# Two transformer layers: three-branch sparse attention, latent attention, gated feed-forward

A Trainium2 kernel in Tile, and a series of changes to it. Each change is traced through the code, then its result is given.

Each stage's input is held feature-major as F32R high and low parts, and `mm3` forms a weight product on TensorE from three matmuls into PSUM banks. Weights stream through `W`: raw DMAs in three slots are converted into `wh` (four slots) and `wl` (three slots), and `take` asserts that pieces are used in the order that `plan` wrote. In the latent attention, work is listed as (lag, closure) entries; `in_order` numbers the lag-0 entries and sorts every other entry to its position plus its lag. Scores and values of eight heads are then issued together with the `fills`, which prepare later heads and the output projection. Semaphores and slot waits follow from the order in which instructions and tile accesses are traced.

## The inputs

The reference program's inputs, by name, type and shape:

~~~text
x: float32 [1, 512, 1024]
a_attn_norm: float32 [1, 1024]
a_w_in: float32 [1, 1024, 2608]
a_q_norm: float32 [1, 64]
a_kcmp_norm: float32 [1, 64]
a_kslc_norm: float32 [1, 64]
a_kwin_norm: float32 [1, 64]
a_cmp_pos_k: float32 [1, 32, 64]
a_cmp_pos_v: float32 [1, 32, 64]
a_cmp_k_w1: float32 [1, 2048, 256]
a_cmp_k_b1: float32 [1, 256]
a_cmp_k_w2: float32 [1, 256, 64]
a_cmp_v_w1: float32 [1, 2048, 256]
a_cmp_v_b1: float32 [1, 256]
a_cmp_v_w2: float32 [1, 256, 64]
a_w_out: float32 [1, 1024, 1024]
kv_norm: float32 [1024]
kv_w_a: float32 [1024, 320]
kv_c_norm: float32 [256]
kv_w_b: float32 [256, 2048]
kv_k_norm: float32 [192]
b_attn_norm: float32 [1, 1024]
b_w_q_a: float32 [1, 1024, 384]
b_q_a_norm: float32 [1, 384]
b_w_q_b: float32 [1, 384, 1536]
b_q_norm: float32 [1, 192]
b_w_out: float32 [1, 1024, 1024]
ffn_norm: float32 [2, 1024]
ffn_w_gate_up: float32 [2, 1024, 5632]
ffn_w_down: float32 [2, 2816, 1024]
~~~

## The kernel

This version passes the check below. Parts that the changes do not touch are left out, as marked.

~~~python
from contextlib import ExitStack
import numpy as np
import concourse.bass as bass
import concourse.tile as tile
from concourse import mybir
F32 = mybir.dt.float32
F32R = mybir.dt.float32r
AF = mybir.ActivationFunctionType
ALU = mybir.AluOpType
PSUM = bass.MemoryType.PSUM
P = 128
T = 512
NT = T // P
D = 1024
NC = D // P
EPS = 1e-6
HEADS = 16
GROUPS = 4
DH = 64
MH = 8
NOPE = 128
ROPE = 64
QL = 384
KVL = 256
FF = 2816
NFC = FF // P
BIG = 1e33
VECS = [("at", 8), ("f0", 8), ("f1", 8), ("kv", 8), ("ba", 8), ("kvc", 2), ("qa", 3), ("kn", 1), ("qn", 1),
        ("q", 1), ("ks", 1), ("kw", 1), ("kc", 1), ("rowok", 1), ("pos_k", 16), ("pos_v", 16)]
ROWS = [("b1k", 256), ("b1v", 256), ("pek", 64), ("peq", 64)]
WRAW = 1152
WCONV = 640
ALIGN = 64
QORDER = (3, 2, 1, 0)
RAW_BUFS, HIGH_BUFS, LOW_BUFS = 3, 4, 3
HIGH_AHEAD, LOW_AHEAD = 1, 2
SPLIT = 2
NSA_BANKS = {"S": ("x", 4), "acc": ("x", 4), "pt": ("pt", 3), "pv": ("pv", 1)}
CUTS = (16, 32, 46, 60, 69, 78, 87, 92, 101, 105, 109, 111, 115, 121, 124, 126)
OUT_STEPS = (17, 32)
RES_STEP = 14
MLA_S_CHUNKS = (3, 4, 6, 7)
MLA_OUT_ORDER = [4 * d + k for kk in ((0, 1), (2,), (3,)) for d in range(4) for k in kk] + list(range(16, 32))
NSA_OUT_ORDER = [4 * d + k for kk in ((0, 1), (2, 3)) for d in range(4) for k in kk] + list(range(16, 32))
class Aligned:
    def __init__(self, pool):
        self.pool = pool
    def tile(self, shape, dtype, **kw):
        n = int(np.prod(shape[1:]))
        t = self.pool.tile([shape[0], -(-n // ALIGN) * ALIGN], dtype, **kw)[:, :n]
        if len(shape) == 2:
            return t
        names = "abcdef"[:len(shape) - 1]
        return t.rearrange(f"p ({' '.join(names)}) -> p {' '.join(names)}", **dict(zip(names, shape[1:])))
class Weights:
    def __init__(self, tc, pool):
# ... lines 57 to 63 left out
        self.conv = {}
    def raw(self, w, k0, nk, c0, n, gain=None, eng="dve"):
        ap = w[k0 * P:(k0 + nk) * P, c0:c0 + n].rearrange("(k p) n -> p k n", p=P)
        self.raws.append((ap, nk, n, None if gain is None else gain[:, k0:k0 + nk], eng))
        return len(self.raws) - 1
    def piece(self, key, r, k0, nk, c0, n):
        self.pieces.append((key, r, k0, nk, c0, n))
    def _dma(self):
        ap, nk, n, gain, eng = self.raws[self.n_dma]
        t = self.pool.tile([P, WRAW], F32, tag="wraw", name="wraw", bufs=RAW_BUFS)
# ... lines 74 to 81 left out
    def _high(self):
# ... lines 83 to 88 left out
        h = self.pool.tile([P, WCONV], F32R, tag="wh", name="wh", bufs=HIGH_BUFS)
# ... lines 90 to 97 left out
    def _low(self):
# ... lines 99 to 102 left out
        l = self.pool.tile([P, WCONV], F32R, tag="wl", name="wl", bufs=LOW_BUFS)
# ... lines 104 to 113 left out
    def prefetch(self, n_dma, n_conv=0):
        while self.n_dma < min(n_dma, len(self.raws)):
            self._dma()
        while self.n_low < n_conv:
            if self.n_high == self.n_low:
                self._high()
            self._low()
    def look(self, high, low):
        last = len(self.pieces)
        while self.n_high < min(self.n_take + high, last):
            self._high()
        while self.n_low < min(self.n_take + low, self.n_high):
            self._low()
    def take(self, key, high=HIGH_AHEAD, low=LOW_AHEAD):
        i = self.n_take
        assert self.pieces[i][0] == key, (key, self.pieces[i])
        self.look(1 + min(high, 1), 1 + low)
        self.look(1 + high, 1 + low)
        r = self.pieces[i][1]
        while self.n_dma <= min(r + 1, len(self.raws) - 1):
            self._dma()
        self.n_take += 1
        return self.conv.pop(i)
def weave(main, fill):
    j = 0
    for i, f in enumerate(main):
# ... lines 140 to 143 left out
    for f in fill[j:]:
        f()
def in_order(entries):
    out, pos = [], 0
    for lag, f in entries:
        out.append((pos + lag, f))
        if lag == 0:
            pos += 1
    return [f for _, f in sorted(out, key=lambda e: e[0])]
# ... lines 153 to 156 left out
class Kernel:
    def __init__(self, ctx, tc, a, out):
# ... lines 159 to 162 left out
        self.cst = Aligned(ctx.enter_context(tc.tile_pool(name="cst", bufs=1)))
        self.main = Aligned(ctx.enter_context(tc.tile_pool(name="main", bufs=1)))
        self.wp = Aligned(ctx.enter_context(tc.tile_pool(name="wp", bufs=1)))
# ... lines 166 to 173 left out
    def pool(self, ctx, name, space=None):
        kw = {} if space is None else {"space": space}
        pool = ctx.enter_context(self.tc.tile_pool(name=name, bufs=1, reuse_waits="tile", **kw))
        return Aligned(pool) if space is None else pool
    def xT(self, d):
        return self.res[:, d]
    def new_xhl(self, first):
        if first:
            x = self.main.tile([P, NC, T], F32R, tag="xT", name="xH")
            self.xH = [x[:, c] for c in range(NC)]
        else:
            x = [self.main.tile([P, 4, T], F32R, tag="xh" + n, name="xH") for n in "ab"]
            self.xH = [x[c // 4][:, c % 4] for c in range(NC)]
        x = self.main.tile([P, NC, T], F32R, tag="xl", name="xL")
        self.xL = [x[:, c] for c in range(NC)]
    def mm(self, out, lhsT, rhs, start, stop):
        self.nc.tensor.matmul(out, lhsT, rhs, start=start, stop=stop)
    def mm3(self, out, lh, ll, rh, rl, start, stop):
        self.mm(out, lh, rh, start, False)
        self.mm(out, lh, rl, False, False)
        self.mm(out, ll, rh, False, stop)
# ... lines 195 to 207 left out
    def consts(self):
        nc, a = self.nc, self.a
        tmp = self.main.tile([P, T], F32, tag="ssq", name="idtmp")[:, :P]
# ... lines 211 to 213 left out
        self.identr = self.cst.tile([P, P], F32R, name="ident")
        nc.vector.tensor_copy(self.identr, tmp)
        self.ident = self.identr.bitcast(F32)
        self.Dc = self.cst.tile([P, NT, 32], F32, name="Dc")
        self.mhalf = self.cst.tile([P, 32], F32, name="mhalf")
        nc.vector.memset(self.mhalf, -0.5)
        self.ones = self.cst.tile([P, P], F32, name="ones")
        nc.vector.memset(self.ones, 1.0)
        warm = self.cst.tile([P, 1], F32, name="warm")
        nc.scalar.activation(warm, self.ones[:, :1], AF.Exp)
        nv = sum(n for _, n in VECS)
        self.vec = self.cst.tile([P, nv], F32, name="vec")
# ... lines 226 to 231 left out
    def more_consts(self):
        nc, a, v = self.nc, self.a, self.v
        self.D0 = self.main.tile([P, T], F32, tag="dist", name="D0")
        nc.scalar.dma_start(self.D0, a["c_dist"])
        nc.scalar.dma_start(self.Dc, a["c_cdist"])
        self.hs = self.cst.tile([P, GROUPS, 8], F32, name="hs")
        nc.scalar.dma_start(self.hs, a["c_hscale"])
        self.gk = []
        for nm in ("ks", "kw", "kc"):
            g = self.cst.tile([P, 1], F32, name="gq" + nm)
            nc.vector.tensor_scalar(g, v[nm], v["q"], -(DH ** -0.5), op0=ALU.mult, op1=ALU.mult)
            self.gk.append(g)
        self.g_qn = self.cst.tile([P, 1], F32, name="g_qn")
        nc.vector.tensor_scalar(self.g_qn, v["qn"], -((NOPE + ROPE) ** -0.5), None, op0=ALU.mult)
    UNITS = {"ksl": (1536, 256, "dve"), "vsl": (1792, 256, "dve"), "kc": (1024, 256, "pool"),
             "vc": (1280, 256, "pool"), "kw": (2048, 256, "dve"), "vwg": (2304, 304, "dve"),
             "q0": (0, 256, "dve"), "q1": (256, 256, "pool"), "q2": (512, 256, "pool"), "q3": (768, 256, "pool")}
    LEAD = ("ksl", "q0", "vwg")
    FILL = ("vsl", "kc", "q1", "w1k", "vc", "kw", "w1v", "q2", "q3")
    def plan(self):
        a, W = self.a, self.W
        w, wo = a["a_w_in"][0], a["a_w_out"][0]
        def kcols(key, w_, K, c0, n, eng="dve", ks=2, gain=None, step=4):
            for k0 in range(0, K, step):
                nk = min(step, K - k0)
                r = W.raw(w_, k0, nk, c0, n, gain, eng)
                for k in range(0, nk, ks):
                    W.piece(key, r, k, min(ks, nk - k), 0, n)
        for u in self.LEAD + self.FILL:
# ... lines 261 to 264 left out
            else:
                kcols(u, a[f"a_cmp_{u[2:]}_w1"][0], 16, 0, 256, "dve")
        for q in range(2):
            for dd in range(NC // 2):
                if q == 0 or dd > 1:
                    kcols(f"o{q}", wo[512 * q:512 * q + 512], 4, 256 * dd, 256, "pool" if q == 0 else "dve")
                elif dd == 0:
                    rr = [W.raw(wo[512:], 0, 4, 256 * e, 256, None, "dve") for e in range(2)]
                    for k in (0, 2):
                        for r in rr:
                            W.piece("o1", r, k, 2, 0, 256)
        def ffn(layer):
            wg, wd = a["ffn_w_gate_up"][layer], a["ffn_w_down"][layer]
            for jp in range(NFC // 2):
                for up in range(2):
                    kcols(f"gu{layer}", wg, NC, FF * up + 256 * jp, 256)
            for dp in range(D // 256):
                kcols(f"dn{layer}", wd, NFC, 256 * dp, 256)
        ffn(0)
        wka, wqa = a["kv_w_a"], a["b_w_q_a"][0]
        for key, w_, n, gain in (("qa", wqa, QL, self.v["ba"]), ("kva", wka, KVL + ROPE, self.v["kv"])):
            for k0, nk in ((0, 3), (3, 3), (6, 2)):
                r = W.raw(w_, k0, nk, 0, n, gain, "dve")
                for k in range(nk):
                    W.piece(key, r, k, 1, 0, n)
        wkb, wqb, wbo = a["kv_w_b"], a["b_w_q_b"][0], a["b_w_out"][0]
        def up(key, w_, nk, n, p, eng):
            r = W.raw(w_, 0, nk, n * p, n, None, eng)
            for k in range(nk):
                W.piece(f"{key}{p}", r, k, 1, 0, n)
        def out(q, d0, d1, eng):
            for dd in range(d0, d1):
                kcols(f"bo{q}", wbo[512 * q:512 * q + 512], 4, 256 * dd, 256, eng)
        for key, p in (("qb", 0), ("kb", 0), ("qb", 1), ("kb", 1), ("qb", 2), ("kb", 2), ("qb", 3)):
            up(key, *((wkb, 2, 512) if key == "kb" else (wqb, 3, 384)), p, "dve")
        up("kb", wkb, 2, 512, 3, "pool")
        out(0, 0, 4, "dve")
        rr = [W.raw(wbo[512:], 0, 4, 256 * dd, 256, None, "dve") for dd in range(2)]
        for k in (0, 2):
            for r in rr:
                W.piece("bo1", r, k, 2, 0, 256)
        out(1, 2, 4, "dve")
        ffn(1)
    def begin_stage(self, first=False):
        self.new_xhl(first)
        self.ssq = self.main.tile([P, T], F32, name="ssq", tag="ssq")
    def finish_chunk(self, d, tmp, gain=None, tag=("qu", 2)):
        nc = self.nc
        x = self.xT(d)
        self.split(self.xH[d], self.xL[d], x, None if gain is None else gain[:, d:d + 1])
        if d == 0:
            nc.scalar.activation(self.ssq, x, AF.Square)
        else:
            sq = tmp.tile([P, T], F32, tag=tag[0], name="sq", bufs=tag[1])
# ... lines 319 to 325 left out
    def row_ss(self, ps, tmp):
        nc = self.nc
        ms = tmp.tile([P, NT], F32, tag="ms", name="ms")
# ... lines 329 to 331 left out
        r = tmp.tile([P, NT], F32, tag="rcol", name="rcol")
        nc.gpsimd.tensor_tensor(r, ms, self.mhalf[:, :NT], op=ALU.pow)
        return ms, r
    def nsa(self):
        with ExitStack() as ctx:
            sb = self.pool(ctx, "nsa_sb")
            self.ps = self.pool(ctx, "nsa_ps", PSUM)
            self.kn = [sb.tile([P, NT, 256], F32, name=f"kn{br}") for br in range(2)]
            self.V = sb.tile([P, 2, NT, GROUPS, P], F32R, name="V")
            self.sg = sb.tile([P, NT, 48], F32, name="sg")
            self.E = sb.tile([P, NT], F32, name="E")
            self.KcH = sb.tile([P, P], F32R, name="KcH")
            self.KcL = sb.tile([DH, P], F32R, name="KcL")
            self.VC = sb.tile([P, GROUPS, P], F32R, name="VC")
            self.kls = [sb.tile([P, T + 32], F32R, name=f"kl{n}") for n in range(3)]
            self.pcs = [sb.tile([P, T], F32R, name=f"pc{n}") for n in range(2)]
# ... lines 348 to 350 left out
            self.qs = sb.tile([P, HEADS, T], F32R, name="qs")
            self.osl = [sb.tile([P, 2, T], F32, name=f"osl{g}", tag=f"osl{g}") for g in range(SPLIT)]
# ... lines 353 to 357 left out
    def bank(self, kind, name, shape=(P, T), dtype=F32):
        tag, bufs = NSA_BANKS[kind]
        return self.ps.tile(list(shape), dtype, tag=tag, name=name, bufs=bufs)
    def o_parts(self, sb, g):
        if g not in self.parts:
            if g < SPLIT:
                x = self.main.tile([P, 2, 2, T], F32R, tag="xh" + "ab"[g], name="oHL")
                self.parts[g] = x[:, 0], x[:, 1]
            else:
                self.parts[g] = [sb.tile([P, 2, T], F32R, tag=tag, name="oHL", bufs=bufs)
                                 for tag, bufs in ((("pp", 2), ("pp", 2)), (("qhl", 1), ("osl0", 1)))[g - SPLIT]]
        return self.parts[g]
    def head_norm(self, tmp, bank, dst, b, hs=None):
        nc = self.nc
        v = bank.rearrange("p (h d) -> p h d", d=DH)
        ss = tmp.tile([P, 8], F32, tag="hss", name="hss", bufs=4)
        def squares():
            nc.scalar.activation(dst, v, AF.Square)
# ... lines 376 to 383 left out
        def scaled():
            nc.vector.tensor_tensor(dst, v, ss.unsqueeze(2).to_broadcast([P, 8, DH]), op=ALU.mult)
        return squares, factors, scaled
    def keys_feat(self, sb, br, g):
        nc = self.nc
        c = 32 * br
        tr = self.bank("pt", "trk")
        for t in range(NT):
            nc.tensor.transpose(tr[:DH, t * P:(t + 1) * P], self.kn[br][:, t, g * DH:(g + 1) * DH], self.ident)
        kh = sb.tile([P, T + 32], F32R, tag="kh", name="kh", bufs=3)[:, :T + c]
        kl = self.kls[self.n_kl % 3][:, :T + c]
        self.n_kl += 1
        gk = self.gk[br][:DH]
        for o in range(2):
            nc.scalar.activation(kh[64 * o:64 * o + 64, c:], tr[:DH], AF.Copy, scale=gk)
        nc.vector.scalar_tensor_tensor(kl[:DH, c:], tr[:DH], gk, kh[:DH, c:].bitcast(F32),
                                       op0=ALU.mult, op1=ALU.subtract)
        if br:
            nc.scalar.copy(kh[:, :c], self.KcH[:, 32 * g:32 * g + 32].bitcast(F32))
            nc.scalar.copy(kl[:DH, :c], self.KcL[:, 32 * g:32 * g + 32].bitcast(F32))
        self.kts[br, g] = (kh, kl)
    def score_pieces(self, sb, g, i, br):
# ... lines 406 to 410 left out
        def head(h):
            if h == 0:
                st["sums"] = sb.tile([P, 4], F32, tag="sums", name="sums", bufs=4)
                st["mins"] = sb.tile([P, 8], F32, tag="mins", name="mins", bufs=4)
                if br:
                    st["c"] = sb.tile([P, 4, 32], F32, tag="sc", name="sc", bufs=2)
                    st["cm"] = sb.tile([P, 4], F32, tag="cm", name="cm", bufs=2)
                    st["cc"] = sb.tile([P, 4], F32, tag="cc", name="cc", bufs=2)
# ... lines 419 to 422 left out
            S = []
# ... lines 424 to 445 left out
        def normed(h):
# ... lines 447 to 451 left out
            sp = st["tiles"][h]
            nc.gpsimd.tensor_scalar(sp[:, :w], sp[:, :w], r, self.sg[:, i, c:c + 1], op0=ALU.mult, op1=ALU.mult)
            self.sps[g, i, br] = st["tiles"]
        def cmp_exp():
# ... lines 456 to 458 left out
        def cmp_normed():
            c, cc = st["c"], st["cc"]
            nc.vector.tensor_reduce(cc, c, axis=mybir.AxisListType.X, op=ALU.add)
            nc.vector.reciprocal(cc, cc)
            nc.vector.tensor_tensor(cc, cc, self.sg[:, i, 12 * g:12 * g + 12:3], op=ALU.mult)
            if i == 0:
                nc.vector.tensor_scalar(cc, cc, self.v["rowok"], None, op0=ALU.mult)
            nc.vector.tensor_tensor(c, c, cc.unsqueeze(2).to_broadcast([P, 4, 32]), op=ALU.mult)
            self.sps[g, i, 2] = hl = sb.tile([P, 4, 2, 32], F32R, tag="chl", name="chl", bufs=2)
            nc.scalar.copy(hl[:, :, 0], c)
# ... lines 469 to 471 left out
    def value_pieces(self, sb, g, i, br):
# ... lines 473 to 475 left out
        tok = slice(i * P, (i + 1) * P)
        fused = g >= SPLIT
        first, last = not (fused and br), br or not fused
        short = i < 2
        def transposed(b):
            pt = self.bank("pt", "pt")
            for h in range(4):
                nc.tensor.transpose(pt[:, h * P:(h + 1) * P], self.sps[g, i, br][h][:, b * P:(b + 1) * P], self.ident)
            ph, pl = self.new_p()
            nc.scalar.copy(ph, pt)
            st[b] = pt, ph, pl
        def cmp_transposed():
# ... lines 488 to 492 left out
            nc.scalar.copy(st["c"][:64], pt[:64].bitcast(F32))
        def low(b):
            pt, ph, pl = st[b]
            nc.vector.tensor_tensor(pl, pt, ph.bitcast(F32), op=ALU.subtract)
        def product(b):
            if b == 0 and first:
                self.pv[g, i] = self.bank("pv", "pv")
            pv = self.pv[g, i]
            _, ph, pl = st.pop(b)
            v = self.V[:, br, b, g]
            start, stop = first and b == 0, last and b == n - 1
            cmp = br and b == n - 1
            if short:
                pv = pv[:DH]
                self.mm(pv, v[:, :DH], ph, start, False)
                self.mm(pv, v[:, DH:], ph, False, False)
                if cmp:
                    self.mm(pv, self.VC[:, g, :DH], st["c"], False, False)
                    self.mm(pv, self.VC[:, g, DH:], st["c"], False, False)
                self.mm(pv, v[:, :DH], pl, False, stop)
            else:
                self.mm(pv, v, ph, start, False)
                if cmp:
                    self.mm(pv, self.VC[:, g], st["c"], False, False)
                self.mm(pv, v, pl, False, stop)
        def halves():
            hi, lo = [self.pv[g, i][r * DH:(r + 1) * DH].rearrange("p (r o q) -> p r o q", o=2, q=P) for r in range(2)]
            return [(hi[:, :, o], lo[:, :, o], slice(64 * o, 64 * o + 64)) for o in range(2)]
        def low_half():
            if not short:
                st["tm"] = sb.tile([P, 2, P], F32, tag="otmp", name="otmp", bufs=1)
                for _, lo, rows in halves():
                    nc.scalar.copy(st["tm"][rows], lo)
        def summed():
            osl = None if fused else self.osl[g][:, :, tok]
            for hi, _, rows in halves():
                if not short:
                    dst = osl if not br else st["tm"]
                    nc.vector.tensor_tensor(dst[rows], hi, st["tm"][rows], op=ALU.add)
                elif not br:
                    nc.scalar.copy(osl[rows], hi)
                elif not fused:
                    nc.vector.tensor_tensor(osl[rows], hi, osl[rows], op=ALU.add)
            if br:
                oh, ol = [x[:, :, tok] for x in self.o_parts(sb, g)]
                if short and fused:
                    for hi, _, rows in halves():
                        nc.scalar.copy(oh[rows], hi)
                        nc.vector.tensor_tensor(ol[rows], hi, oh[rows].bitcast(F32), op=ALU.subtract)
                    return
                if not short and not fused:
                    nc.gpsimd.tensor_tensor(osl, osl, st["tm"], op=ALU.add)
                st["o"] = osl if not fused else st["tm"]
                nc.scalar.copy(oh, st["o"])
# ... lines 547 to 560 left out
        return body, ([low_half, summed] if last else []) + ([low_part] if br else [])
    def attend(self, steps, score, value, fills):
        prev = None
        tail = []
# ... lines 565 to 572 left out
    def nsa_attention(self, sb):
# ... lines 574 to 576 left out
        self.new_sp = lambda: sb.tile([P, T], F32, tag="sp", name="sp", bufs=8)
        late = {}
        def late_ring():
            if "p" not in late:
                late["p"] = self.main.tile([P, NC, T], F32R, tag="xl", name="pring")
                late["n"] = 0
            return late["p"]
        def new_p():
            if "on" not in late:
                pp = sb.tile([P, 2, T], F32R, tag="pp", name="pp", bufs=2)
# ... lines 587 to 604 left out
        for kv in "kv":
            w2[kv] = sb.tile([P, 2, DH], F32, name="w2" + kv, tag="w2")
            nc.sync.dma_start(w2[kv], a[f"a_cmp_{kv}_w2"][0].rearrange("(k p) n -> p k n", p=P))
        blkHL = self.main.tile([P, 2, 2, 4, P], F32R, tag="xha", name="blkHL")
        cbuf = self.main.tile([P, 2048], F32, tag="xhb", name="cbuf")
# ... lines 610 to 621 left out
        def row_scales():
            st = bank("pt", "rowst")
            ss = sb.tile([P, 8], F32, name="rowss")
# ... lines 625 to 627 left out
            ms = sb.tile([P, 8], F32, name="rowms")
            r = sb.tile([P, 8], F32, name="rowr")
            nc.vector.tensor_scalar(ms, ss, 1.0 / D, EPS, op0=ALU.mult, op1=ALU.add)
            nc.gpsimd.tensor_tensor(r, ms, self.mhalf[:, :8], op=ALU.pow)
            rneg = sb.tile([P, 4], F32, name="rneg")
# ... lines 633 to 638 left out
        def gates(t, src):
            nc.scalar.activation(self.sg[:, t], src, AF.Exp, scale=rs["neg"][:, t:t + 1])
            nc.vector.tensor_scalar(self.sg[:, t], self.sg[:, t], 1.0, None, op0=ALU.add)
            nc.vector.reciprocal(self.sg[:, t], self.sg[:, t])
        def banks(u, b):
            if u == "q0":
                return [bank("S", "acc") for _ in range(2)]
            if u == "vwg" and b == 0:
                return [bank("acc", "acc"), bank("pv", "acc")]
            return [bank("acc", "acc") for _ in range(2)]
        def projection(u):
            st = {}
            def product(k, b, t):
                if k == 0 and b == 0 and t == 0:
                    st["banks"] = banks(u, b)
                if b == 0 and t == 0:
                    st["w"] = W.take(u)
                wh, wl = st["w"]
                o = st["banks"][b][:, t * 256:t * 256 + 256]
                if u in ("kc", "vc"):
                    tok = slice(256 * b + t, 256 * b + t + 255, 2)
                else:
                    tok = slice((2 * b + t) * P, (2 * b + t + 1) * P)
                for kk in range(2):
                    c = 2 * k + kk
                    self.mm3(o, self.xH[c][:, tok], self.xL[c][:, tok], wh[:, kk], wl[:, kk],
                             c == 0 and t == 0, c == NC - 1 and t == 1)
# ... lines 666 to 681 left out
            def norm(b, k):
                return lambda: st["norm"][b][k]()
            def q_tiles():
                st["u"] = [sb.tile([P, 8, DH], F32, tag="qu", name="qu", bufs=2) for _ in range(2)]
# ... lines 686 to 693 left out
            def q_high(b, o):
                src, hi, _ = q_parts(b)[o]
                nc.scalar.copy(hi, src)
            def q_parts(b):
                g0 = 4 * int(u[1])
                qs = self.qs[:, g0:g0 + 4, 256 * b:256 * b + 256].rearrange("p (a o) q -> p a o q", o=2)
                tr = st["tr", b].rearrange("p a t q -> p a (t q)")
                return [(tr[DH * o:DH * o + DH], qs[:DH, :, o], qs[DH:, :, o]) for o in range(2)]
# ... lines 702 to 738 left out
        def compression(kv):
            st = {}
            def blocks(gg):
                if gg == 0:
                    st["b1"] = sb.tile([P, 256], F32, tag="b1", name="b1")
# ... lines 744 to 756 left out
            def halves(k):
                self.split(blkHL[:, k % 2, 0], blkHL[:, k % 2, 1], blk[:, k % 2].rearrange("p m g j -> p m (g j)"))
            def product(k, j):
                if k == 0 and j == 0:
                    st["acc"] = bank("acc", "accm")
                wh, wl = W.take("w1" + kv)
                for kk in range(2):
                    m = 4 * k + 2 * j + kk
                    self.mm3(st["acc"][:, :256], blkHL[:, k % 2, 0, m % 4], blkHL[:, k % 2, 1, m % 4],
                             wh[:, kk], wl[:, kk], m == 0, m == 15)
            def gelu_a():
                zu = sb.tile([P, 2, 256], F32, tag="qu", name="zu", bufs=2)
# ... lines 769 to 781 left out
            def hidden():
# ... lines 783 to 785 left out
                st["hb"] = hb = sb.tile([P, 512], F32, tag="qu", name="hb", bufs=2)
                st["hT"] = hT = hb[:, :256].rearrange("p (k j) -> p k j", k=2)
                nc.scalar.copy(hT, tr[:, :256].rearrange("p (k j) -> p k j", k=2))
            def k_out():
# ... lines 790 to 792 left out
                st["ss"] = ss = sb.tile([P, 1], F32, tag="ss", name="ssc")
# ... lines 794 to 831 left out
        def residual():
            late["on"] = True
            self.res = self.main.tile([P, NC, T], F32, tag="xT", name="xT")
            for n in range(2):
                nc.scalar.dma_start(self.res[:, 4 * n:4 * n + 4], x[:, 4 * n:4 * n + 4])
        def o_piece(q, j):
            oh, ol = [[self.parts[2 * q + k // 2][r][:, k % 2] for k in range(4)] for r in range(2)]
            self.out_piece(f"o{q}", j // 4, j % 4, 4, oh, ol, lambda kind, n: bank("pt" if q and j >= 16 else kind, n), cur)
# ... lines 840 to 863 left out
        for j in NSA_OUT_ORDER:
            o_piece(1, j)
            if j % 4 == 3:
                self.finish_chunk(j // 4, sb, self.v["f0"])
    def out_piece(self, key, d, k, nk, oh, ol, bank, pc):
        nc, W = self.nc, self.W
        if d % 2 == 0 and k % 2 == 0:
            pc[k, d // 2] = W.take(key)
        if k == 0:
            pc["acc", d] = bank("acc", "oacc")
        wh, wl = pc[k - k % 2, d // 2]
        cs = slice((d % 2) * P, (d % 2) * P + P)
        self.mm3(pc["acc", d], wh[:, k % 2, cs], wl[:, k % 2, cs], oh[k], ol[k], k == 0, k == nk - 1)
        if k == nk - 1:
            nc.vector.tensor_tensor(self.xT(d), pc.pop(("acc", d)), self.xT(d), op=ALU.add)
    def ffn(self, layer):
        nc, W = self.nc, self.W
        last = layer == 1
        with ExitStack() as ctx:
            sb = self.pool(ctx, f"ffn{layer}_sb")
            ps = self.pool(ctx, f"ffn{layer}_ps", PSUM)
            hH = sb.tile([P, NFC, T], F32R, name="hH")
            hL = sb.tile([P, NFC, T], F32R, name="hL")
            rB = sb.tile([P, T], F32, name="rB")
            key = f"gu{layer}"
            acc = None
            def norm():
                tp = ps.tile([P, T], F32, tag="tr", name="ssp", bufs=2)
                ms, r = self.row_ss(tp, sb)
                tb = ps.tile([P, T], F32, tag="tr", name="rbp", bufs=2)
# ... lines 894 to 896 left out
            for jp in range(NFC // 2):
                acc = [[ps.tile([P, T], F32, tag="acc", name="acc", bufs=6) for _ in range(2)] for _ in range(2)]
# ... lines 899 to 909 left out
                for j in range(2):
                    f = 2 * jp + j
                    tg = sb.tile([P, T], F32, tag="tg", name="tg", bufs=2)
                    tu = sb.tile([P, T], F32, tag="tu", name="tu", bufs=2)
# ... lines 914 to 921 left out
            for dp in range(NC // 2):
                acc = [ps.tile([P, T], F32, tag="acc", name="dacc", bufs=6) for _ in range(2)]
# ... lines 924 to 930 left out
                for j in range(2):
# ... lines 932 to 935 left out
                    else:
                        o = sb.tile([P, T], F32, tag="oo", name="oo", bufs=2)
# ... lines 938 to 945 left out
    def mla_tables(self, sb):
        nc, a = self.nc, self.a
        self.M0 = self.main.tile([P, T], F32, tag="dist", name="M0")
        nc.scalar.dma_start(self.M0, a["c_mask"])
        cos = sb.tile([P, NT, ROPE], F32, tag="spB", name="cos", bufs=4)
        sin = sb.tile([P, NT, ROPE], F32, tag="spB", name="sin", bufs=4)
# ... lines 952 to 954 left out
        gpe = sb.tile([P, 2 * ROPE], F32, tag="spB", name="gpe", bufs=4)
        nc.scalar.dma_start(gpe, a["l_rows"][:, 512:])
        for j, nm in enumerate("kq"):
            gb = gpe[:, j * ROPE:(j + 1) * ROPE]
            gbb = gb.unsqueeze(1).to_broadcast([P, NT, ROPE])
            c = sb.tile([P, NT, ROPE], F32, name="tc" + nm)
            s = sb.tile([P, NT, ROPE], F32, name="ts" + nm)
# ... lines 962 to 964 left out
    def rope(self, sb, dst, src, nm, t, n):
        nc = self.nc
        tc_, ts_ = self.rope_t[nm]
        A = sb.tile([P, 2, ROPE], F32, tag="ra", name="ra", bufs=1)[:, :n]
        B = sb.tile([P, 2, ROPE], F32, tag="rb", name="rb", bufs=1)[:, :n]
# ... lines 970 to 973 left out
    def mla_attn(self, sb, ps):
        nc, W = self.nc, self.W
        BANKS = {"S": 2, "pt": 2, "pv": 1, "acc": 3}
        def bank(tag, name):
            return ps.tile([P, T], F32, tag=tag, name=name, bufs=BANKS[tag])
        def tok(t):
            return slice(t * P, (t + 1) * P)
        kpe = sb.tile([P, NT, ROPE], F32, name="kpe")
        pess = sb.tile([P, NT], F32, name="pess")
        e = sb.tile([P, NT], F32, name="erow")
# ... lines 984 to 987 left out
        def down(key, n, width, tags, parts, gain, lag):
            st = {"u": {}}
            def product(c, t):
                if c == 0:
                    st[t] = bank(tags[t], "acc")
                if t == 0:
                    st["w"] = W.take(key)
                wh, wl = st["w"]
                self.mm3(st[t][:, :width], self.xH[c][:, tok(t)], self.xL[c][:, tok(t)], wh[:, 0], wl[:, 0],
                         c == 0, c == NC - 1)
            def copied(t):
                if t == 0:
                    st["ss"] = sb.tile([P, NT], F32, tag="lss", name="lss", bufs=2)
                st["u"][t] = u = sb.tile([P, T], F32, tag="spA", name="lu", bufs=4)
                nc.scalar.copy(u[:, :width], st[t][:, :width])
            def squares(t):
                junk = sb.tile([P, T], F32R, tag="ph", name="lsq", bufs=2)
                nc.scalar.activation(junk[:, :n], st["u"][t][:, :n], AF.Square, accum_out=st["ss"][:, t:t + 1])
            def factors():
                nc.vector.scalar_tensor_tensor(st["ss"], st["ss"], 1.0 / n, e, op0=ALU.mult, op1=ALU.add)
                nc.gpsimd.tensor_tensor(st["ss"], st["ss"], self.mhalf[:, :NT], op=ALU.pow)
            def scaled(t):
                u = st["u"][t]
                nc.vector.tensor_scalar(u[:, :n], u[:, :n], st["ss"][:, t:t + 1], None, op0=ALU.mult)
            def feat(c):
                st["tr"] = tr = bank("pt", "trl")
                for t in range(NT):
                    nc.tensor.transpose(tr[:, tok(t)], st["u"][t][:, c * P:(c + 1) * P], self.ident)
                nc.scalar.activation(parts()[0][:, c], tr, AF.Copy, scale=gain[:, c:c + 1])
            def feat_low(c):
                h, l = parts()
                nc.vector.scalar_tensor_tensor(l[:, c], st["tr"], gain[:, c:c + 1], h[:, c].bitcast(F32),
                                               op0=ALU.mult, op1=ALU.subtract)
            def rope_key(t):
                pe = sb.tile([P, ROPE], F32, tag="pe", name="pe", bufs=2)
                nc.vector.tensor_scalar(pe, st["u"][t][:, KVL:KVL + ROPE], low["r"][:, t:t + 1], None, op0=ALU.mult)
                sq = sb.tile([P, ROPE], F32, tag="pesq", name="pesq", bufs=2)
                nc.scalar.activation(sq, pe, AF.Square, accum_out=pess[:, t:t + 1])
                self.rope(sb, kpe[:, t].unsqueeze(1), pe.unsqueeze(1), "k", t, 1)
            def key_squares():
                nc.vector.tensor_scalar(pess, pess, 1.0 / (NOPE + ROPE), EPS, op0=ALU.mult, op1=ALU.add)
            out = []
            for c in range(NC):
                for t in range(NT):
                    out.append((0, lambda c=c, t=t: product(c, t)))
                    if c == NC - 1:
                        out.append((-0.9, lambda t=t: copied(t)))
                if c == 0 and key == "qa":
                    out.append((6, row_scales))
            out += [(t / 4 - 0.3, lambda t=t: squares(t)) for t in range(NT)] + [(1, factors)]
            out += [(lag + t / 10, lambda t=t: scaled(t)) for t in range(NT)]
            for c in range(n // P):
                out += [(lag + 1 + 1 * c, lambda c=c: feat(c)), (lag + 2 + 1 * c, lambda c=c: feat_low(c))]
            if width > n:
                out += [(1 + 2 * t, lambda t=t: rope_key(t)) for t in range(NT)] + [(9, key_squares)]
            return out
        qa = [sb.tile([P, 3, T], F32R, name="qa" + x) for x in "HL"]
        def ck_parts():
            if "ck" not in low:
                low["ck"] = [self.main.tile([P, 2, T], F32R, tag="xh" + x, name="ck") for x in "ab"]
            return low["ck"]
        hd = {h: {} for h in range(MH)}
        V = {}
        oT = {}
        pc = {}
        def tokens(part):
            if "tok" not in low:
                low["tok"] = self.main.tile([P, NC * T], F32, tag="xl", name="tok_buf")
            tb = low["tok"]
            if part == "kn":
                return tb[:, 0:1024].rearrange("p (t h d) -> p t h d", t=NT, h=2)
# ... lines 1059 to 1063 left out
        def keys(p):
            st = {"w": []}
            def product(t, k):
                if t == 0:
                    st["w"].append(W.take(f"kb{p}"))
                    if k == 0:
                        V[p] = [sb.tile([P, 2, NT, P], F32R, tag="V" + x, name="V" + x, bufs=2) for x in "HL"]
                if k == 0:
                    st[t] = bank("acc", "kacc")
                wh, wl = st["w"][k]
                ckH, ckL = ck_parts()
                self.mm3(st[t], ckH[:, k, tok(t)], ckL[:, k, tok(t)], wh[:, 0], wl[:, 0], k == 0, k == 1)
            def view(t):
                return st[t].rearrange("p (h s d) -> p h s d", h=2, s=2)
            def squares(t):
                st["ss", t] = ss = sb.tile([P, 2], F32, tag="mss", name="mss", bufs=4)
                for h in range(2):
                    nc.scalar.activation(tokens("kn")[:, t, h], view(t)[:, h, 0], AF.Square, accum_out=ss[:, h:h + 1])
                nc.scalar.copy(V[p][0][:, :, t], view(t)[:, :, 1])
            def factors(t):
                ss = st["ss", t]
                nc.vector.tensor_scalar(ss, ss, 1.0 / (NOPE + ROPE), pess[:, t:t + 1], op0=ALU.mult, op1=ALU.add)
                nc.gpsimd.tensor_tensor(ss, ss, self.mhalf[:, :2], op=ALU.pow)
                nc.vector.tensor_tensor(V[p][1][:, :, t], view(t)[:, :, 1], V[p][0][:, :, t].bitcast(F32), op=ALU.subtract)
            def scaled(t):
                ss = st["ss", t]
                nc.vector.tensor_tensor(tokens("kn")[:, t], view(t)[:, :, 0],
                                        ss.unsqueeze(2).to_broadcast([P, 2, NOPE]), op=ALU.mult)
                for h in range(2):
                    nc.gpsimd.tensor_scalar(tokens("kp")[:, t, h], kpe[:, t].unsqueeze(1).to_broadcast([P, 2, ROPE]),
                                            ss[:, h:h + 1], 1.0, op0=ALU.mult, op1=ALU.mult)
            out = []
            for t in range(NT):
                out += [(0, lambda t=t, k=k: product(t, k)) for k in range(2)]
                out += [(-0.9, lambda t=t: squares(t)), (0.2, lambda t=t: factors(t)), (0.5, lambda t=t: scaled(t))]
            return out
        def queries(p):
            st = {"w": []}
            qaH, qaL = qa
            def product(t, k):
                if t == 0:
                    st["w"].append(W.take(f"qb{p}", *((1, 0) if k == 2 else ())))
                if k == 0:
                    st[t] = bank("acc", "qacc")
                wh, wl = st["w"][k]
                self.mm3(st[t][:, :384], qaH[:, k, tok(t)], qaL[:, k, tok(t)], wh[:, 0], wl[:, 0], k == 0, k == 2)
                if t == NT - 1:
                    W.look(min(k, 1), 1 if k else 0)
            def view(t):
                return st[t][:, :384].rearrange("p (h d) -> p h d", h=2)
            def squares(t):
                st["ss", t] = ss = sb.tile([P, 2], F32, tag="mss", name="mssq", bufs=4)
                junk = tokens("qn")[:, t].rearrange("p h d -> p (h d)")[:, :NOPE + ROPE]
                for h in range(2):
                    nc.scalar.activation(junk, view(t)[:, h], AF.Square, accum_out=ss[:, h:h + 1])
            def factors(t):
                self.rsqrt(st["ss", t], st["ss", t], NOPE + ROPE)
            def scaled(t):
                ss = st["ss", t]
                st["u", t] = u = sb.tile([P, 2, ROPE], F32, tag="qpu", name="qpu", bufs=2)
                nc.vector.tensor_tensor(tokens("qn")[:, t], view(t)[:, :, :NOPE],
                                        ss.unsqueeze(2).to_broadcast([P, 2, NOPE]), op=ALU.mult)
                nc.vector.tensor_tensor(u, view(t)[:, :, NOPE:], ss.unsqueeze(2).to_broadcast([P, 2, ROPE]), op=ALU.mult)
            def rotated(t):
                self.rope(sb, tokens("qp")[:, t], st["u", t], "q", t, 2)
            out = []
            for t in range(NT):
                out += [(0, lambda t=t, k=k: product(t, k)) for k in range(3)]
                out += [(-0.9, lambda t=t: squares(t)), (0.2, lambda t=t: factors(t)), (3.3, lambda t=t: scaled(t)),
                        (4.3, lambda t=t: rotated(t))]
            return out
        def feature_major(part, h):
            p, d = h // 2, hd[h]
            st = {}
            def turned():
# ... lines 1139 to 1144 left out
                if part == "qp":
                    for o in range(2):
                        hd[2 * p + o]["qp"] = q = sb.tile([P, T], F32R, tag="qp", name="qp", bufs=3)
# ... lines 1148 to 1150 left out
                for x in "HL":
                    d[part + x] = sb.tile([P, T], F32R, tag=part + x, name=part + x, bufs=3)
# ... lines 1153 to 1169 left out
            return [(0, turned), (0.3, low_part)]
        def keys_feat(h):
            return feature_major("kn", h) + feature_major("kp", h)
        def queries_feat(p):
            return feature_major("qn", 2 * p) + feature_major("qn", 2 * p + 1) + feature_major("qp", 2 * p)
        sps = {}
        def score_pieces(h):
            st = {}
            def block(n):
# ... lines 1179 to 1181 left out
                S = bank("S", "S")
# ... lines 1183 to 1189 left out
                sp = sb.tile([P, T if big else 256], F32, tag="spA" if big else "spB", name="sp", bufs=4)
                m = sb.tile([P, 2], F32, tag="st", name="st", bufs=8)
# ... lines 1192 to 1204 left out
        edge = [sb.tile([P, 256], F32R, name="edge" + x) for x in "hl"]
        for x in edge:
            nc.vector.tensor_scalar(x[:, :P], self.ident, 0.0, None, op0=ALU.mult)
        def value_pieces(h):
            st = {}
            def transposed(b):
                pt = bank("pt", "pt")
                for i in range(b, NT):
                    nc.tensor.transpose(pt[:, tok(i)], sps[h, i][:, tok(b)], self.ident)
                c = b * P
                if b == NT - 1:
                    st[b] = pt[:, c:], edge[0][:, P:], edge[1][:, P:], edge
                else:
                    ph, pl = [sb.tile([P, T], F32R, tag="p" + x, name="p" + x, bufs=2) for x in "hl"]
                    st[b] = pt[:, c:], ph[:, c:], pl[:, c:], (ph[:, c:], pl[:, c:])
                nc.scalar.copy(st[b][1], st[b][0])
# ... lines 1221 to 1223 left out
            def product(b):
                if b == 0:
                    st["pv"] = bank("pv", "pv")
                ph, pl = st[b][3]
                VH, VL = [v[:, h % 2, b] for v in V[h // 2]]
                o = st["pv"][:, min(b * P, T - 256):]
                self.mm(o, VH, ph, b == 0, False)
                self.mm(o, VL, ph, False, False)
                self.mm(o, VH, pl, False, b == NT - 1)
            def high_out():
                if h % 2 == 0:
                    oT[h // 2] = [sb.tile([P, 2, T], F32R, tag="mo" + x, name="mo" + x, bufs=3) for x in "hl"]
                nc.scalar.copy(oT[h // 2][0][:, h % 2], st["pv"])
            def low_out():
                oh, ol = oT[h // 2]
                nc.vector.tensor_tensor(ol[:, h % 2], st["pv"], oh[:, h % 2].bitcast(F32), op=ALU.subtract)
            body = [lambda: transposed(0)]
            for b in range(NT):
# ... lines 1242 to 1247 left out
        def o_piece(q, j):
            oh, ol = [[oT[2 * q + k // 2][x][:, k % 2] for k in range(4)] for x in range(2)]
            self.out_piece(f"bo{q}", j // 4, j % 4, 4, oh, ol, lambda _, name: bank("S" if q and j // 4 in MLA_S_CHUNKS else "acc", name), pc)
        def o_pieces(a, b):
            return [(0, lambda j=j: o_piece(0, j)) for j in range(a, b)]
        lead = down("qa", QL, QL, ("acc", "acc", "acc", "pv"), lambda: qa, self.v["qa"], 8)
        lead += down("kva", KVL, KVL + ROPE, ("S", "S", "acc", "acc"), ck_parts, self.v["kvc"], 4)
        lead += queries(0) + keys(0) + queries_feat(0) + queries(1) + keys_feat(0) + keys_feat(1) + keys(1)
        for f in in_order(lead):
            f()
        fills = [[] for _ in range(MH + 2)]
        fills[0] = in_order(keys_feat(2))
        both = in_order(queries_feat(1) + queries(2) + keys_feat(3))
        fills[1], fills[2] = both[:len(both) // 2 + 8], both[len(both) // 2 + 8:]
        fills[3] = in_order(keys(2) + queries_feat(2) + keys_feat(4) + keys_feat(5))
        fills[4] = in_order(queries(3))
        fills[5] = in_order(keys(3) + queries_feat(3) + keys_feat(6) + keys_feat(7) + o_pieces(0, 8))
        fills[6] = in_order(o_pieces(8, 18))
        fills[7] = in_order(o_pieces(18, 30))
        fills[8] = in_order(o_pieces(30, 32))
        self.attend([(h,) for h in range(MH)], score_pieces, value_pieces, fills)
        self.begin_stage()
        for j in MLA_OUT_ORDER:
# ... lines 1271 to 1276 left out
def shape_constants():
# ... lines 1278 to 1288 left out
    def rows(v):
        return np.concatenate([v, v], axis=1).reshape(NT, P, ROPE).swapaxes(0, 1)
    return {"c_dist": dist, "c_mask": mask, "c_cdist": cdist,
            "c_hscale": np.broadcast_to(np.tile((2.0 ** (-(np.arange(HEADS) + 1.0))).astype(f).reshape(GROUPS, 1, 4),
# ... lines 1293 to 1295 left out
    def cols(v):
        return np.asarray(v).reshape(-1, P).T
    def dup(v):
        return np.concatenate([np.asarray(v)] * 2).reshape(P, 1)
# ... lines 1300 to 1313 left out
WEIGHTS = ["a_w_in", "a_cmp_k_w1", "a_cmp_k_w2", "a_cmp_v_w1", "a_cmp_v_w2", "a_w_out", "kv_w_a", "kv_w_b",
# ... lines 1315 to 1320 left out
def kernel(**inputs):
# ... lines 1322 to 1325 left out
    aps = {n[3:]: nc.dram_tensor(n, v.shape, mybir.dt.from_np(v.dtype), kind="ExternalInput").ap()
           for n, v in arrays.items()}
    out = nc.dram_tensor("out_yT", (D, T), F32, kind="ExternalOutput").ap()
# ... lines 1329 to 1333 left out
~~~

## The check

Each version is built for the chip and then run in the instruction-level simulator with its race detector on. The run must end, and the outputs must be finite and agree with the reference within bounds. A version can fail by a data race (a PSUM bank conflict among them), a semaphore race, a deadlock, NaN or inf, wrong values, a read of memory that it has not written, or a refusal by the build. The simulator fills memory that was never written with NaN and refuses most reads of bytes that still belong to an earlier tile. Tile gives a tile its slot at its first write; tiles of one tag take their slots in the order in which the code first writes them, while other ready work may be reordered; a deadlock over slots is found when the kernel is built.

## Change 1, to the kernel above

~~~diff
--- before.py
+++ after.py
@@ -1039,7 +1039,7 @@
             for c in range(n // P):
                 out += [(lag + 1 + 1 * c, lambda c=c: feat(c)), (lag + 2 + 1 * c, lambda c=c: feat_low(c))]
             if width > n:
-                out += [(1 + 2 * t, lambda t=t: rope_key(t)) for t in range(NT)] + [(9, key_squares)]
+                out += [(4 + 3 * t, lambda t=t: rope_key(t)) for t in range(NT)] + [(18, key_squares)]
             return out
         qa = [sb.tile([P, 3, T], F32R, name="qa" + x) for x in "HL"]
         def ck_parts():
@@ -1252,7 +1252,8 @@
             return [(0, lambda j=j: o_piece(0, j)) for j in range(a, b)]
         lead = down("qa", QL, QL, ("acc", "acc", "acc", "pv"), lambda: qa, self.v["qa"], 8)
         lead += down("kva", KVL, KVL + ROPE, ("S", "S", "acc", "acc"), ck_parts, self.v["kvc"], 4)
-        lead += queries(0) + keys(0) + queries_feat(0) + queries(1) + keys_feat(0) + keys_feat(1) + keys(1)
+        q1 = queries(1)
+        lead += queries(0) + keys(0) + queries_feat(0) + q1[:14] + keys_feat(0) + keys_feat(1) + keys(1)
         for f in in_order(lead):
             f()
         fills = [[] for _ in range(MH + 2)]
~~~

The change delays the rope_key and key_squares entries of down and puts only the first fourteen entries of queries(1) into lead. Two things are to be checked: whether all four token blocks of pair 1 are written to tokens("qn") and tokens("qp") before queries_feat(1) reads them, and whether key_squares has rescaled pess before the first factors of keys(0) reads it.

`queries` appends seven entries per token block: three products, `squares`, `factors`, `scaled` and `rotated`. `q1[:14]` is therefore t = 0 and 1, and the fills hold `queries(2)` and `queries(3)` but not the other fourteen entries. `scaled` and `rotated` write `tokens("qn")[:, t]` and `tokens("qp")[:, t]`, so blocks 2 and 3 still hold what `queries(0)` wrote. `queries_feat(1)` gives heads 2 and 3 the queries of pair 0 for tokens 256 to 511.

The two `down` calls give 64 lag-0 entries and `queries(0)` twelve, so `keys(0)` starts at position 76. Its `factors(0)` sorts at 78.2 and `factors(1)` at 80.2, while `key_squares` sorts at 64 + 18 = 82. `rope_key(3)`, at 77, has filled `pess`, but columns 0 and 1 are read as raw sums, without 1/192 and EPS. Heads 0 and 1 get wrong key factors for tokens 0 to 255.

This second fault is issued earlier, yet both faults read written, finite data, so both surface only as wrong outputs.

Verdict: it gives wrong values.

Result: the version gave wrong values.

~~~text
output 0 (1, 512, 1024): relative error 5.294e-01 (under 2e-2 is asked for); farthest at (0, 509, 754): -16.24481964111328 for 29.439620971679688
~~~

## Change 2, to the kernel above

~~~diff
--- before.py
+++ after.py
@@ -1252,7 +1252,8 @@
             return [(0, lambda j=j: o_piece(0, j)) for j in range(a, b)]
         lead = down("qa", QL, QL, ("acc", "acc", "acc", "pv"), lambda: qa, self.v["qa"], 8)
         lead += down("kva", KVL, KVL + ROPE, ("S", "S", "acc", "acc"), ck_parts, self.v["kvc"], 4)
-        lead += queries(0) + keys(0) + queries_feat(0) + queries(1) + keys_feat(0) + keys_feat(1) + keys(1)
+        q1 = queries(1)
+        lead += queries(0) + keys(0) + queries_feat(0) + q1[:14] + keys_feat(0) + keys_feat(1) + keys(1)
         for f in in_order(lead):
             f()
         fills = [[] for _ in range(MH + 2)]
~~~

The change builds the queries(1) list separately and adds only its first fourteen entries to lead. Two things are to be checked: whether tokens("qn") and tokens("qp") hold pair 1 in all four token blocks when queries_feat(1) reads them, and whether the W.take and W.look calls that are issued still keep the qb1 and kb1 pieces in planned order within the wh and wl slots.

Each token block contributes seven entries to `queries`: three products, `squares`, `factors`, `scaled` and `rotated`. Fourteen entries are t = 0 and 1. The fills add `queries(2)` and `queries(3)`, so blocks 2 and 3 of pair 1 get no products, no `scaled` and no `rotated`. `tokens("qn")[:, 2:]` and `tokens("qp")[:, 2:]` keep the values that `queries(0)` wrote there. `queries_feat(1)`, in `both`, turns all four blocks, so heads 2 and 3 score tokens 256 to 511 with queries made from the `qb0` columns.

The three `W.take("qb1")` calls sit under `if t == 0:`, so all three are issued. Of the calls on `W`, only the `W.look` calls at `t == NT - 1` are lost. The next take, of `kb1`, itself calls `self.look(1 + min(high, 1), 1 + low)`, which completes that piece's conversion. The take follows the t = 1 products, the last readers of the `qb1` tiles, so `wh` and `wl` slots come free.

The weights are in order. The stale query blocks are finite and make the attention of heads 2 and 3 wrong.

Verdict: it gives wrong values.

Result: the version gave wrong values.

~~~text
output 0 (1, 512, 1024): relative error 3.958e-01 (under 2e-2 is asked for); farthest at (0, 412, 466): -42.96674346923828 for -7.075317859649658
~~~

## Change 3, to the kernel above

~~~diff
--- before.py
+++ after.py
@@ -1032,7 +1032,7 @@
                     out.append((0, lambda c=c, t=t: product(c, t)))
                     if c == NC - 1:
                         out.append((-0.9, lambda t=t: copied(t)))
-                if c == 0 and key == "qa":
+                if c == 0 and key == "kva":
                     out.append((6, row_scales))
             out += [(t / 4 - 0.3, lambda t=t: squares(t)) for t in range(NT)] + [(1, factors)]
             out += [(lag + t / 10, lambda t=t: scaled(t)) for t in range(NT)]
~~~

The change issues row_scales from the kva call of down, six positions after that call's first group of products, where it was issued from the qa call. Two things are to be checked: whether e is written before the factors entry of the qa call reads it, and whether low["r"] is set before the first rope_key scales by it.

Each `down` call contributes NC × NT = 32 lag-0 products, so the qa products take positions 0 to 31 and the kva products 32 to 63. `factors` of the qa call has lag 1 after 32 entries and sorts at 33. It reads `e` as the added operand of `scalar_tensor_tensor`. `row_scales`, which fills `e`, now follows the four products of c = 0 in the kva call with lag 6, and sorts at 32 + 4 + 6 = 42. In the version it starts from it sorted at 4 + 6 = 10.

The read at 33 is thus traced before the write at 42, and no dependency can put the write first. `erow` gets its slot at its first write, so at the read its bytes are still those of an earlier tile, and the check refuses the access. On a chip, leftover bytes would enter the normalisation of the query latents.

`low["r"]` is first needed by `rope_key(0)` at 64 + 1 = 65, after 42, so the second place holds. The read of `e` is what breaks.

Verdict: it reads memory that it has not written, or goes out of bounds.

Result: the version read memory that it had not written, or went out of bounds.

~~~text
RuntimeError: Attempt to read data for sbuf tensor erow_7337 (id: 1014) accessed memory that's potentially conflicting with
  - hH_4766 (line 50, 
~~~

## Change 4, to the kernel above

~~~diff
--- before.py
+++ after.py
@@ -461,8 +461,6 @@
             nc.vector.tensor_reduce(cc, c, axis=mybir.AxisListType.X, op=ALU.add)
             nc.vector.reciprocal(cc, cc)
             nc.vector.tensor_tensor(cc, cc, self.sg[:, i, 12 * g:12 * g + 12:3], op=ALU.mult)
-            if i == 0:
-                nc.vector.tensor_scalar(cc, cc, self.v["rowok"], None, op0=ALU.mult)
             nc.vector.tensor_tensor(c, c, cc.unsqueeze(2).to_broadcast([P, 4, 32]), op=ALU.mult)
             self.sps[g, i, 2] = hl = sb.tile([P, 4, 2, 32], F32R, tag="chl", name="chl", bufs=2)
             nc.scalar.copy(hl[:, :, 0], c)
@@ -476,7 +474,7 @@
         tok = slice(i * P, (i + 1) * P)
         fused = g >= SPLIT
         first, last = not (fused and br), br or not fused
-        short = i < 2
+        short = i < 2 and (g > 1 or (g == 1 and br == 1))
         def transposed(b):
             pt = self.bank("pt", "pt")
             for h in range(4):
@@ -520,7 +518,7 @@
             return [(hi[:, :, o], lo[:, :, o], slice(64 * o, 64 * o + 64)) for o in range(2)]
         def low_half():
             if not short:
-                st["tm"] = sb.tile([P, 2, P], F32, tag="otmp", name="otmp", bufs=1)
+                st["tm"] = sb.tile([P, 2, P], F32, tag="otmp", name="otmp", bufs=2)
                 for _, lo, rows in halves():
                     nc.scalar.copy(st["tm"][rows], lo)
         def summed():
@@ -640,6 +638,8 @@
             nc.scalar.activation(self.sg[:, t], src, AF.Exp, scale=rs["neg"][:, t:t + 1])
             nc.vector.tensor_scalar(self.sg[:, t], self.sg[:, t], 1.0, None, op0=ALU.add)
             nc.vector.reciprocal(self.sg[:, t], self.sg[:, t])
+            if t == 0:
+                nc.vector.tensor_scalar(self.sg[:, t, 0:48:3], self.sg[:, t, 0:48:3], self.v["rowok"], None, op0=ALU.mult)
         def banks(u, b):
             if u == "q0":
                 return [bank("S", "acc") for _ in range(2)]
~~~

The change moves the rowok factor from cmp_normed into gates, narrows short to later groups and one branch of group 1, and gives otmp two slots. Two things are to be checked: whether product, low_half and summed bring every half of pv into osl exactly once for each group and branch, and whether columns 0:48:3 of sg are exactly the gates that cmp_normed reads.

For g = 0 and 1 `fused` is false, so `first` and `last` hold in both branches and each branch opens its own pv. With `short` false, `self.mm(pv, v, ph, start, False)` puts the high-V product in rows 0 to 63 and the low-V product in rows 64 to 127. `low_half` copies the latter into `tm`; `summed` adds `hi`, into `osl` for br 0, or into `tm` for br 1, which the gpsimd add brings into `osl`. In group 1, br 1, i < 2, both halves of V accumulate into the same 64 rows, and `summed` adds `hi` to `osl` once. Groups 2 and 3 share one pv between branches, and `g > 1` gives both branches the same `short`. The extra `otmp` slot costs 1,024 bytes a partition and only loosens reuse.

`cmp_normed` reads columns 12g + 0, 3, 6, 9. Over four groups these are 0, 3, …, 45, exactly `0:48:3`. `gates` scales block t = 0, the block `i == 0` selected, after its reciprocal on the same tile. The factor enters the same product once.

Verdict: it passes the check.

Result: the version passed the check.

## Change 5, to the kernel above

~~~diff
--- before.py
+++ after.py
@@ -282,11 +282,14 @@
                 kcols(f"dn{layer}", wd, NFC, 256 * dp, 256)
         ffn(0)
         wka, wqa = a["kv_w_a"], a["b_w_q_a"][0]
-        for key, w_, n, gain in (("qa", wqa, QL, self.v["ba"]), ("kva", wka, KVL + ROPE, self.v["kv"])):
-            for k0, nk in ((0, 3), (3, 3), (6, 2)):
-                r = W.raw(w_, k0, nk, 0, n, gain, "dve")
-                for k in range(nk):
-                    W.piece(key, r, k, 1, 0, n)
+        for k0, nk in ((0, 3), (3, 3), (6, 2)):
+            r = W.raw(wka, k0, nk, 0, KVL + ROPE, self.v["kv"], "dve")
+            for k in range(nk):
+                W.piece("kva", r, k, 1, 0, KVL + ROPE)
+        for k0, nk in ((0, 3), (3, 3), (6, 2)):
+            r = W.raw(wqa, k0, nk, 0, QL, self.v["ba"], "dve")
+            for k in range(nk):
+                W.piece("qa", r, k, 1, 0, QL)
         wkb, wqb, wbo = a["kv_w_b"], a["b_w_q_b"][0], a["b_w_out"][0]
         def up(key, w_, nk, n, p, eng):
             r = W.raw(w_, 0, nk, n * p, n, None, eng)
@@ -295,7 +298,7 @@
         def out(q, d0, d1, eng):
             for dd in range(d0, d1):
                 kcols(f"bo{q}", wbo[512 * q:512 * q + 512], 4, 256 * dd, 256, eng)
-        for key, p in (("qb", 0), ("kb", 0), ("qb", 1), ("kb", 1), ("qb", 2), ("kb", 2), ("qb", 3)):
+        for key, p in (("kb", 0), ("qb", 0), ("kb", 1), ("qb", 1), ("qb", 2), ("kb", 2), ("qb", 3)):
             up(key, *((wkb, 2, 512) if key == "kb" else (wqb, 3, 384)), p, "dve")
         up("kb", wkb, 2, 512, 3, "pool")
         out(0, 0, 4, "dve")
@@ -1032,20 +1035,21 @@
                     out.append((0, lambda c=c, t=t: product(c, t)))
                     if c == NC - 1:
                         out.append((-0.9, lambda t=t: copied(t)))
-                if c == 0 and key == "qa":
+                if c == 0 and key == "kva":
                     out.append((6, row_scales))
             out += [(t / 4 - 0.3, lambda t=t: squares(t)) for t in range(NT)] + [(1, factors)]
             out += [(lag + t / 10, lambda t=t: scaled(t)) for t in range(NT)]
             for c in range(n // P):
                 out += [(lag + 1 + 1 * c, lambda c=c: feat(c)), (lag + 2 + 1 * c, lambda c=c: feat_low(c))]
             if width > n:
-                out += [(1 + 2 * t, lambda t=t: rope_key(t)) for t in range(NT)] + [(9, key_squares)]
+                out += [(4 + 3 * t, lambda t=t: rope_key(t)) for t in range(NT)] + [(18, key_squares)]
             return out
-        qa = [sb.tile([P, 3, T], F32R, name="qa" + x) for x in "HL"]
-        def ck_parts():
-            if "ck" not in low:
-                low["ck"] = [self.main.tile([P, 2, T], F32R, tag="xh" + x, name="ck") for x in "ab"]
-            return low["ck"]
+        ckH = sb.tile([P, 2, T], F32R, name="ckH")
+        ckL = sb.tile([P, 2, T], F32R, name="ckL")
+        def q_parts():
+            if "qa" not in low:
+                low["qa"] = [self.main.tile([P, 3, T], F32R, tag="xh" + x, name="qa") for x in "ab"]
+            return low["qa"]
         hd = {h: {} for h in range(MH)}
         V = {}
         oT = {}
@@ -1071,7 +1075,6 @@
                 if k == 0:
                     st[t] = bank("acc", "kacc")
                 wh, wl = st["w"][k]
-                ckH, ckL = ck_parts()
                 self.mm3(st[t], ckH[:, k, tok(t)], ckL[:, k, tok(t)], wh[:, 0], wl[:, 0], k == 0, k == 1)
             def view(t):
                 return st[t].rearrange("p (h s d) -> p h s d", h=2, s=2)
@@ -1099,7 +1102,7 @@
             return out
         def queries(p):
             st = {"w": []}
-            qaH, qaL = qa
+            qaH, qaL = q_parts()
             def product(t, k):
                 if t == 0:
                     st["w"].append(W.take(f"qb{p}", *((1, 0) if k == 2 else ())))
@@ -1250,13 +1253,14 @@
             self.out_piece(f"bo{q}", j // 4, j % 4, 4, oh, ol, lambda _, name: bank("S" if q and j // 4 in MLA_S_CHUNKS else "acc", name), pc)
         def o_pieces(a, b):
             return [(0, lambda j=j: o_piece(0, j)) for j in range(a, b)]
-        lead = down("qa", QL, QL, ("acc", "acc", "acc", "pv"), lambda: qa, self.v["qa"], 8)
-        lead += down("kva", KVL, KVL + ROPE, ("S", "S", "acc", "acc"), ck_parts, self.v["kvc"], 4)
-        lead += queries(0) + keys(0) + queries_feat(0) + queries(1) + keys_feat(0) + keys_feat(1) + keys(1)
+        lead = down("kva", KVL, KVL + ROPE, ("acc", "acc", "acc", "pv"), lambda: (ckH, ckL), self.v["kvc"], 8)
+        lead += down("qa", QL, QL, ("S", "S", "acc", "acc"), q_parts, self.v["qa"], 4)
         for f in in_order(lead):
             f()
+        for f in in_order(keys(0) + queries(0) + keys_feat(0) + keys_feat(1) + queries_feat(0) + keys(1)):
+            f()
         fills = [[] for _ in range(MH + 2)]
-        fills[0] = in_order(keys_feat(2))
+        fills[0] = in_order(keys_feat(2) + queries(1))
         both = in_order(queries_feat(1) + queries(2) + keys_feat(3))
         fills[1], fills[2] = both[:len(both) // 2 + 8], both[len(both) // 2 + 8:]
         fills[3] = in_order(keys(2) + queries_feat(2) + keys_feat(4) + keys_feat(5))
~~~

The change runs the kva projection before qa, swaps which result occupies the xha and xhb slots, reorders the weight plan, and moves queries(1) into fills[0]. Two things are to be checked: whether the tiles of q_parts are first written after the last product reading xH, and whether every W.take meets its piece in planned order with wh and wl slots free.

`lead` holds the two `down` calls: kva products at positions 0 to 31, qa at 32 to 63, the last reader of `xH`. `feat(0)` of qa first writes a `q_parts` tile at 64 + 4 + 1 = 69. `queries` calls `q_parts()` while its list is built, but that is after the loop over `lead`, so the tiles exist. [P, 3, T] fits a slot that held [P, 4, T]. `row_scales` sorts at 10, before `factors` at 33 and `rope_key(0)` at 36; `key_squares`, at 50, precedes the loop with `keys(0)`.

After kva and qa the plan lists kb0, qb0, kb1, qb1, qb2, kb2, qb3, kb3. The second loop takes kb0, qb0, kb1; `fills[0]` takes qb1; later fills take the rest in that order. A `queries` list fills four `wh` and three `wl` slots, because its third take passes (1, 0). The next low conversion comes from `W.look` after `product(3, 1)`, past the first piece's last reader. A `keys` list needs two pieces and one ahead, three `wl` slots. In the second loop `scaled(3)` and `rotated(3)` of `queries(0)` sort at 23.3 and 24.3, before `queries_feat(0)` turns `qn` from 24 and `qp` at 26.

Verdict: it passes the check.

Result: the version passed the check.
